# A change to a kernel

A Trainium2 kernel in Tile. Each change is traced through the code before it is run; then its result is given, and at the end why.

## The inputs

From the reference program:

~~~python
D_MODEL = 1024
BATCH = 1
SEQ = 1024
DEPTH = 1
ATT_HEAD_DIM = 64
D_ATT = D_MODEL // 2
N_ATT_HEADS = D_ATT // ATT_HEAD_DIM
D_CONV = D_MODEL // 2
N_CONV_GROUPS = 8
CONV_WIDTH = 31
Q_BLOCK = 128
LN_EPS = 1e-5
GATE_INIT_STD = 0.02
DEEPNORM_ALPHA = (2 * DEPTH) ** 0.25
DEEPNORM_BETA = (8 * DEPTH) ** -0.25
IN_WIDTHS = (D_ATT, D_ATT, D_ATT, D_ATT, D_CONV, D_CONV, D_CONV, D_MODEL, D_MODEL)
D_IN = sum(IN_WIDTHS)
_first_inputs = first_inputs
_narrow_inputs = first_inputs
DEPTH_2 = 2
NORM_EPS = 1e-5
N_EVEN = (DEPTH_2 + 1) // 2
N_ODD = DEPTH_2 // 2
POOL_WINDOWS = (2, 4, 8, 16)
N_POOL_GROUPS = len(POOL_WINDOWS)
POOL_WIDTH = D_MODEL
POOL_GC = POOL_WIDTH // N_POOL_GROUPS
CONV_WIDTH_2 = D_MODEL
CONV_K = 3
EVEN_WIDTH = POOL_WIDTH + CONV_WIDTH_2
EVEN_IN = POOL_WIDTH + 3 * CONV_WIDTH_2 + EVEN_WIDTH
HEAD_DIM = 64
N_HEADS = D_MODEL // HEAD_DIM
N_KV_HEADS = 2
GROUP = N_HEADS // N_KV_HEADS
ATTN_WIDTH = N_HEADS * HEAD_DIM
WINDOW = 128
CHUNK = 64
def setup_inputs(seed=0):
    out = dict(first_inputs(seed))
    for name, value in second_inputs(seed + 1).items():
        if name != "x":
            out[name + "_2"] = value
    for name, value in third_inputs(seed + 2).items():
        if name != "x":
            out[name + "_3"] = value
    return out
def setup_inputs(seed=0):
    import zlib
    import numpy as np
    out = dict(_drawn_inputs(seed))
    spreads = {}
    factors = {'b_out_odd_2': 8.0, 'conv_b_3': 2.735, 'ple_norm_w_3': 4.041}
    for name, (base, spread) in spreads.items():
        noise = np.random.default_rng([zlib.crc32(name.encode()), seed]).standard_normal(out[name].shape)
        drawn = base * np.exp(spread * noise) if base else spread * noise
        out[name] = __import__('jax').numpy.asarray(drawn.astype(out[name].dtype))
    for name, factor in factors.items():
        out[name] = (out[name] * factor).astype(out[name].dtype)
    return out
~~~

## The kernel

This version passes the check below. Parts that the changes do not touch are left out, as marked.

~~~python
import math
from contextlib import ExitStack, contextmanager
import numpy as np
import concourse.bass as bass
import concourse.tile as tile
from concourse import mybir
F32 = mybir.dt.float32
F32R = mybir.dt.float32r
BF16 = mybir.dt.bfloat16
I32 = mybir.dt.int32
AF = mybir.ActivationFunctionType
ALU = mybir.AluOpType
AX = mybir.AxisListType
PSUM = bass.MemoryType.PSUM
DRAM = bass.MemoryType.DRAM
S = 1024
D = 1024
HALF = 512
NEG = -1e30
ROUND = 12582912.0
TWO_PI = 2 * math.pi
def parts(x, bits):
    a = float(np.float32(math.floor(x * 2.0 ** bits) / 2.0 ** bits))
    b = float(np.float32(math.floor((x - a) * 2.0 ** (bits + 10)) / 2.0 ** (bits + 10)))
    return a, b, float(np.float32(x - a - b))
LN2 = parts(math.log(2.0), 10)
PI2 = parts(TWO_PI, 7)
def halves():
    return ((0, slice(0, HALF)), (1, slice(HALF, S)))
def half(h):
    return slice(h * HALF, (h + 1) * HALF)
class Act:
    def __init__(self, core, n, tag, pools):
        self.core, self.n, self.tag, self.pools, self.t = core, n, tag, pools, {}
# ... lines 35 to 40 left out
    def put(self, k, h, src, eng=None):
        self.core.split_into(src, *self.at(k, h), eng)
    def scaled(self, k, h, src, scale, early=None):
        hi, lo = self.at(k, h)
        nc = self.core.nc
        if early:
            t, a, b = early
            nc.scalar.activation(hi, t, AF.Identity, scale=a, bias=b)
# ... lines 49 to 51 left out
class Core:
    def __init__(self, ctx, tc, I):
        self.tc, self.nc, self.I = tc, tc.nc, I
        nc = self.nc
        self.cp = ctx.enter_context(tc.tile_pool(name="consts", bufs=1))
        self.wp = ctx.enter_context(tc.tile_pool(name="weights", bufs=3))
        self.pp = ctx.enter_context(tc.tile_pool(name="psum", bufs=4, space=PSUM))
        self.dp = ctx.enter_context(tc.tile_pool(name="spill", bufs=1, space=DRAM))
        self.uid = 0
        self.bg, self.rate, self.hooks, self.mark = [], 0, [], None
# ... lines 62 to 67 stand in the diff
        self.ones = self.cp.tile([128, 128], F32, name="ones")
        nc.gpsimd.memset(self.ones, 1.0)
        self.identb = self.cp.tile([128, 128], BF16, name="identb")
        nc.gpsimd.tensor_copy(self.identb, self.ident)
    def n(self, base):
        self.uid += 1
        return f"{base}_{self.uid}"
    @contextmanager
    def pool(self, name, bufs=1, side=None):
        with self.tc.tile_pool(name=name, bufs=bufs, side=side, reuse_waits="tile") as p:
            yield p
    def activation(self):
        return Act(self, 8, "y", self.ypools)
    def const(self, name, shape, dt=F32, pool=None):
        t = (pool or self.cp).tile(list(shape), dt, name=name)
        self.nc.sync.dma_start(t, self.I[name])
# ... lines 84 to 91 stand in the diff
        raw = self.wp.tile([128, a, b], F32, tag="wraw", name=self.n("wraw"), bufs=2)
        return [raw] + [self.wp.tile([128, a, b], F32R, tag=t, name=self.n(t)) for t in ("whi", "wlo")]
    def weight(self, src, a, b, eng=None):
        raw, hi, lo = self.weight_tiles(a, b)
# ... lines 96 to 102 left out
        ps = self.mm_bank()
        for i in range(n):
            nc.tensor.matmul(ps[:, 0:128], a, a, start=i == 0, stop=i == n - 1)
    def split_into(self, src, hi, lo, eng=None):
        self.nc.scalar.copy(hi, src)
        (eng or self.nc.gpsimd).tensor_sub(lo, src, hi.bitcast(F32))
    def mm3(self, ps, w, x, half, first=True, last=True, cols=slice(None)):
        hi, lo = w
        n, total = 0, 3 * x.n
        for k in range(x.n):
            xh, xl = x.at(k, half)
            for a, b in ((hi, xh), (hi, xl), (lo, xh)):
                ins = self.nc.tensor.matmul(ps, a[:, k, :], b[:, cols], start=first and n == 0, stop=last and n == total - 1).ins
# ... lines 116 to 124 left out
    def dense(self, srcs, x, evac, group=1):
        self.dense_list([(src, lambda hf, ps, i=i: evac(i, hf, ps)) for i, src in enumerate(srcs)], x, group)
    def dense_list(self, items, x, group=1):
        load = lambda its: [self.weight(src, x.n, 128) for src, _ in its]
        for g in range(0, len(items), group):
# ... lines 130 to 135 left out
            loaded = load(its)
            for h in range(2):
                for w, (_, evac) in zip(loaded, its):
                    self.one(w, x, h, evac)
    def dense_half(self, srcs, x, evac, h, cols=slice(0, HALF), eng=None):
        for i, src in enumerate(srcs):
            self.one(self.weight(src, x.n, 128, eng), x, h, lambda hf, ps, i=i: evac(i, ps), cols)
    def one(self, w, x, h, evac, cols=slice(0, HALF)):
        ps = self.mm_bank()[:, 0:cols.stop - cols.start]
        self.mm3(ps, w, x, h, cols=cols)
        evac(h, ps)
        self.tick()
    def tick(self):
        for _ in range(min(self.rate, len(self.bg))):
# ... lines 150 to 160 left out
    def act(self, out, in_, func, **kw):
        ins = self.nc.scalar.activation(out, in_, func, **kw).ins
        if self.pre is not None:
            self.after(ins, self.pre)
        self.users.append(ins)
# ... lines 166 to 177 left out
        for _ in range(3):
# ... lines 179 to 184 left out
    def exp(self, pool, x):
# ... lines 186 to 188 left out
        ts = nc.vector.tensor_scalar
# ... lines 190 to 200 left out
        ts(b, n, 127.0, 8388608.0, op0=ALU.add, op1=ALU.mult)
        nc.vector.tensor_mul(x, x, b.bitcast(F32))
    def score_bank(self):
        self.turn = (self.turn + 1) % 3
        return self.pp.tile([128, HALF], F32, tag="stat", name=self.n("stat"), bufs=1) if self.turn == 2 else self.aux_bank()
    def stat_bank(self):
        self.turn = (self.turn + 1) % len(self.stat_tags)
        tag = self.stat_tags[self.turn]
        return self.aux_bank() if tag == "aux" else self.pp.tile([128, HALF], F32, tag="stat", name=self.n("stat"), bufs=1)
    def col_sums(self, ps, at, accs, n=4):
# ... lines 211 to 215 left out
        ps = self.stat_bank()
# ... lines 217 to 219 left out
        row = pool.tile([128, n * 128], F32, tag=tag, name=self.n(tag), bufs=bufs)
# ... lines 221 to 223 left out
        ps = self.stat_bank()
# ... lines 225 to 228 left out
class Squares:
    def __init__(self, K, pool, n=HALF, tag="sq", bufs=2, key=0, engines=None):
        self.engines = engines or (K.nc.vector, K.nc.gpsimd)
        self.K, self.pool, self.n, self.tag, self.bufs, self.key, self.accs, self.count = K, pool, n, tag, bufs, key, [], 0
    def add(self, src, scale=1.0):
        K, nc = self.K, self.K.nc
# ... lines 235 to 244 left out
    def total(self):
        self.K.nc.vector.tensor_add(self.accs[0], self.accs[0], self.accs[1])
        return self.accs[:1]
class Norm:
    def __init__(self, K, tmp, y, gcol, eps, keys=(0, 1)):
        self.K, self.tmp, self.y, self.gcol, self.eps, self.keys = K, tmp, y, gcol, eps, keys
        self.acc, self.row = {}, {}
# ... lines 252 to 255 left out
    def scale(self, k, hf, src, early=None):
        self.y.scaled(k, hf, src, self.gcol[:, k:k + 1], early)
    def finish(self, hf):
        K = self.K
        self.row[hf] = K.spread(K.ypools[0], K.inverse_rms(self.tmp, self.acc[hf].total(), self.eps, D), "row")
def block1(K, hold, g0, then):
    nc, tc, I = K.nc, K.tc, K.I
    right = lambda st, name: st.enter_context(K.pool(name, side="right"))
    left = lambda st, name: st.enter_context(K.pool(name))
    w_in = I["w_in"]
    K.spill = {}
    K.tables("sigmoid_and_others")
    es1, ex = ExitStack(), ExitStack()
    p1, px = left(es1, "p1"), right(ex, "px")
    x = Act(K, 8, "x", (px, px))
    bin_ = p1.tile([128, 44], F32, name="b_in")
    with K.pool("pr") as pr:
        K.warm(37)
        K.first = [K.weight_tiles(8, 128) for _ in range(2)]
# ... lines 275 to 278 left out
        def put(ks, hf):
            for k in ks:
                raw = pr.tile([128, HALF], F32, name=f"xraw{k}{hf}")
                nc.sync.dma_start(raw, I["xT"][k][:, half(hf)])
                x.put(k, hf, raw, nc.vector)
        a, b = slice(0, 4), slice(4, 8)
        weight(0, a)
        put([0], 0)
        weight(1, a)
        put([1, 2, 3], 0)
        weight(0, b)
        weight(1, b)
        put(range(4, 8), 0)
        nc.gpsimd.dma_start(bin_, I["b_in"])
        put(range(8), 1)
    K.constants()
    mask = p1.tile([128, 128], BF16, name="attmaskb")
    v = p1.tile([128, 8, 512], F32, name="v")
    with K.pool("pa") as pa:
        nc.gpsimd.tensor_copy(mask, K.const("att_mask", (128, 128), pool=pa))
        projections(K, pa, bin_, x, v)
# ... lines 300 to 306 stand in the diff
    if True:
        pl = left(el, "pl")
        lng, lnb = K.const("ln_g", (128, 8), pool=pl), K.const("ln_b", (128, 8), pool=pl)
        with ExitStack() as em:
            pm = left(em, "pm")
            m = Act(K, 8, "m", (pm, pm))
            with K.pool("pz") as pz:
                merge(K, pm, pz, m, cz, az)
            ex.close()
            hp = right(hold, "h")
            h = [hp.tile([128, S], F32, name=f"h{e}") for e in range(8)]
# ... lines 318 to 325 left out
            nc.vector.tensor_reduce(bgm, bg2, axis=AX.X, op=ALU.add)
# ... lines 327 to 344 left out
            nc.vector.tensor_reduce(gsum, bb, axis=AX.X, op=ALU.add)
# ... lines 346 to 348 left out
            def finish(hf, engines=None):
                t = [a[:, half(hf)] for a in h]
                sg, rows = Squares(K, pl, bufs=4, key="g", engines=engines), []
                def center():
                    total = ln[hf].center(t, lambda e, a: sg.add(a, lng[:, e:e + 1]))
                    nc.vector.scalar_tensor_tensor(cross[hf], total, bgm, cross[hf], op0=ALU.mult, op1=ALU.add)
                def factors():
                    ps = K.stat_bank()
                    K.col_sums(ps, 0, ln[hf].sq.total())
                    K.col_sums(ps, 4, sg.total())
# ... lines 359 to 383 left out
        K.ypools[1] = right(hold, "yb")
        center, factors, scale, row = finish(1, (nc.vector, nc.vector))
        K.hooks, K.pinned = [center] + wait(5) + [factors] + wait(1) + [scale] + wait(2) + [row], True
        more = then(h, n0)
        K.pinned = False
# ... lines 389 to 391 left out
    def __init__(self, K, pool, dim, eps, n=HALF, bufs=2, engines=None):
        self.engines = engines
        self.K, self.pool, self.dim, self.eps, self.n, self.bufs, self.count = K, pool, dim, eps, n, bufs, 0
    def add(self, t, eng=None):
        K, nc = self.K, self.K.nc
# ... lines 397 to 405 left out
    def center(self, t, more=None):
        K, nc = self.K, self.K.nc
        row = K.stat_bank()[:, :self.n]
        K.in_turn(nc.tensor.matmul(row, K.ones, self.s, start=True, stop=True))
# ... lines 410 to 419 left out
def spilled(K, name, j, hs, t):
    if (name, j) not in K.spill:
        K.spill[name, j] = K.dp.tile([128, S], F32, name=K.n("sp_" + name))
    K.nc.sync.dma_start(K.spill[name, j][:, hs], t)
def projections(K, pa, bin_, x, v):
    nc, I = K.nc, K.I
# ... lines 426 to 450 left out
    K.rate = 4
    for j in range(4):
        conv_tile(j)
    for hf in range(2):
        ps = [K.mm_bank() for _ in range(2)]
# ... lines 456 to 460 left out
        for p, (_, evac) in zip(ps, items):
            evac(hf, p)
    K.dense_list(items[2:], x)
    for c in range(2):
        wa, wb = K.weight(I["w_v"][c, 0], 4, 256), K.weight(I["w_v"][c, 1], 4, 256)
        for tb in range(8):
            ps = K.mm_bank()
            n = 0
            for k in range(8):
                wh, wl = (wa, wb)[k // 4]
                xh, xl = x.at(k, tb // 4)
                ts = slice(tb % 4 * 128, (tb % 4 + 1) * 128)
# ... lines 473 to 489 left out
def conv_branch(K, pb):
# ... lines 491 to 494 left out
    def stretch(q):
        hs, ln, t = slice(q * Q, (q + 1) * Q), LayerNorm(K, pb, 512, 1e-5, Q, 1), []
        def load():
            for j in range(4):
                t.append(T("lnt", 4))
                nc.sync.dma_start(t[j], K.spill["conv", j][:, hs])
            for a in t:
                ln.add(a)
        def factor():
            ln.r = ln.factor()
        def gated(j):
# ... lines 506 to 514 left out
            nc.vector.reciprocal(g, g)
            nc.gpsimd.tensor_mul(z, z, g)
            spilled(K, "cz", j, hs, z)
        return [load, lambda: ln.center(t), factor] + [lambda j=j: gated(j) for j in range(4)]
    return [s for q in range(S // Q) for s in stretch(q)]
def attention1(K, pb, bin_, x, v, mask):
    nc, I = K.nc, K.I
    w_in = I["w_in"]
    b8 = pb.tile([128, 4], F32, name="b8")
    nc.vector.tensor_scalar_mul(b8, bin_[:, 0:4], 0.125)
    qk = {}
    def project(name, p):
        hi = pb.tile([128, S], F32R, tag=name + "h", name=K.n(name + "h"), bufs=2)
        lo = pb.tile([128, S], F32R, tag=name + "l", name=K.n(name + "l"), bufs=2)
        qk[name, p] = (hi, lo)
        def ev(_, hf, ps):
            hs = half(hf)
            f = pb.tile([128, HALF], F32, tag="qkf", name=K.n("qkf"), bufs=2)
            if name == "q":
                nc.scalar.activation(f, ps, AF.Identity, bias=b8[:, p:p + 1], scale=0.125)
            else:
                nc.scalar.activation(f, ps, AF.Identity, bias=bin_[:, 4 + p:5 + p])
            K.split_into(f, hi[:, hs], lo[:, hs])
        K.dense([w_in[p if name == "q" else 4 + p]], x, ev)
    def gate(i):
        def ev(_, hf, ps):
            t = pb.tile([128, HALF], F32, tag="gt", name=K.n("gt"), bufs=1)
            nc.scalar.activation(t, ps, AF.Identity, bias=bin_[:, 28 + i:29 + i])
# ... lines 543 to 546 left out
    K.bg += conv_branch(K, pb)
    late = []
    K.rate = 2
    for p in range(4):
# ... lines 551 to 554 left out
        (qh, ql), (kh, kl) = qk["q", p], qk["k", p]
        for n in range(8):
            tb = n if p < 3 else 7 - n
            with K.tc.high_priority(offset=2000):
                o = attention_step(K, pb, p, tb, qh, ql, kh, kl, v, mask, o if n % 4 else None)
                if n % 4 == 3:
                    hs = half(tb // 4)
                    zt = pb.tile([128, HALF], F32, tag="zt", name=K.n("zt"), bufs=1)
                    nc.sync.dma_start(zt, K.spill["za", p][:, hs])
                    nc.vector.tensor_mul(zt, o, zt)
                    if p < 3:
                        spilled(K, "az", p, hs, zt)
                    else:
                        late.append((tb // 4, zt))
            if n in fill:
                fill[n]()
    K.drain()
    def gated(c):
# ... lines 573 to 588 stand in the diff
def attention_step(K, pb, p, tb, qh, ql, kh, kl, v, mask, o):
    nc = K.nc
    L = (tb + 1) * 128
# ... lines 592 to 625 stand in the diff
            else:
                nc.vector.tensor_copy(wt[:, s0:s0 + ns, :], src)
        wts.append(wt)
    if o is None:
        o = K.mm_bank()
    oc = slice((tb % 4) * 128, (tb % 4) * 128 + 128)
    for sb in range(tb + 1):
        for hh in range(2):
            hd = 2 * p + hh
            nc.tensor.matmul(o[hh * 64:hh * 64 + 64, oc], v[:, sb, hd * 64:hd * 64 + 64], wts[hh][:, sb, :],
                             start=sb == 0, stop=sb == tb)
    return o
def merge(K, pm, pz, m, cz, az):
    nc, I = K.nc, K.I
    K.tables("sigmoid_and_others")
    b2 = K.const("b_conv_proj", (128, 8), pool=pm)
    for e in range(8):
# ... lines 643 to 645 left out
        ps = {}
        order = (1, 0) if e < 7 else (0, 1)
        for hf in order:
            ps[hf] = K.mm_bank()
            K.mm3(ps[hf], wc, cz, hf)
        for hf in order:
# ... lines 652 to 654 left out
            nc.sync.dma_start(ga, K.spill["g", e][:, hs])
            nc.sync.dma_start(gc, K.spill["g", 8 + e][:, hs])
# ... lines 657 to 659 left out
            K.mm3(psa, wa, az, hf)
            nc.vector.tensor_mul(ga, psa, ga)
            nc.vector.tensor_add(ga, ga, gc)
            m.put(e, hf, ga)
def even(K, h, norm, pe):
    nc, I = K.nc, K.I
    y, row = norm.y, norm.row
    win = I["w_in_even_2"]
    cw = K.const("conv_w_2", (128, 8, 3), pool=pe)
    psc = K.const("pool_scale_2", (128, 8), pool=pe)
    ic = K.const("pool_count", (128, 4, 16), pool=pe)
    row2, sz, wp, up = {}, {}, {}, {}
    def silu_z(j):
        def ev(hf, ps):
            if hf == 0 and j not in sz:
                sz[j] = pe.tile([128, S], F32, tag="sz", name=K.n("sz"), bufs=2)
# ... lines 676 to 762 left out
    third = ExitStack()
    sz[2] = third.enter_context(K.pool("pt", side="right")).tile([128, S], F32, name="sz2")
    early = [pool_in(0, i) for i in range(2)] + [silu_z(e) for e in range(3)]
    first = lambda hf: [K.one(K.weight(src, 8, 128), y, hf, ev) for src, ev in early]
    def rest(pm, s5):
# ... lines 768 to 774 left out
        third.close()
# ... lines 776 to 791 left out
def rope_tables(K, pool):
    nc, I = K.nc, K.I
    cs = pool.tile([128, S], F32, name="rope_c")
    sn = pool.tile([128, S], F32, name="rope_s")
    f = K.const("rope_freq", (128, 2), pool=pool)
    pi = pool.tile([128, S], I32, name="rope_i")
    nc.sync.dma_start(pi, I["positions_2"].to_broadcast([128, S]))
# ... lines 799 to 808 left out
    K.act(cs, cs, AF.Sin, scale=0.5)
# ... lines 810 to 812 left out
class Odd:
    def __init__(self, K, h, norm, po, pq, rope):
        nc = K.nc
        self.K, self.h, self.norm, self.po, self.pq, self.rope = K, h, norm, po, pq, rope
        self.bo = K.const("b_in_odd_2", (128, 18), pool=po)
        self.sink = K.const("attn_sinks_2", (128, 8, 2), pool=po)
        self.b8, self.bz = po.tile([128, 8], F32, name="bq8"), po.tile([128, 8], F32, name="bz")
        nc.vector.tensor_scalar_mul(self.b8, self.bo[:, 0:8], 0.125)
        nc.vector.tensor_scalar_mul(self.bz, self.bo[:, 10:18], 0.5)
        self.mask = po.tile([128, 4, 256], BF16, name="swmask")
        m32 = K.const("sw_mask", (128, 256), pool=pq)
        for i in range(4):
            nc.vector.tensor_copy(self.mask[:, i, :], m32)
        nc.vector.memset(self.mask[:, 0, 0:128], NEG)
        self.q, self.z, self.om = {}, {}, {}
    def linear(self, ps, hf, scale, b):
        f = self.pq.tile([128, HALF], F32, tag="f", name=self.K.n("f"), bufs=2)
        self.K.nc.vector.tensor_mul(f, ps, self.norm.row[hf])
        self.K.nc.scalar.activation(f, f, AF.Identity, scale=scale, bias=b)
        return f
    def gate(self, j):
        K, nc = self.K, self.K.nc
        def ev(hf, ps):
            if hf == 0:
                self.z[j] = self.po.tile([128, S], F32, tag="z", name=K.n("z"), bufs=2)
            z, b = self.z[j][:, half(hf)], self.bz[:, j:j + 1]
            t = self.pq.tile([128, HALF], F32, tag="zt", name=K.n("zt"), bufs=1)
            nc.vector.tensor_mul(z, ps, self.norm.row[hf])
            K.act(t, z, AF.Tanh, scale=0.5, bias=b)
# ... lines 842 to 844 left out
    def rotated(self, col, scale, b, tag, bufs, out, key):
        K, nc = self.K, self.K.nc
        swap = [i ^ 8 if i < 16 else i for i in range(32)]
        cs, sn = self.rope
        def ev(hf, ps):
            hs = half(hf)
            if hf == 0:
                out[key] = tuple(self.po.tile([128, S], F32R, tag=tag + c, name=K.n(tag + c), bufs=bufs) for c in "hl")
            f = self.linear(ps, hf, scale, b)
            sw = self.pq.tile([128, HALF], F32, tag="sw", name=K.n("sw"), bufs=1)
# ... lines 855 to 862 left out
    def values(self):
        K, nc = self.K, self.K.nc
        self.v = self.po.tile([128, 8, 128], F32, name="v_t")
        def ev(hf, ps):
            f = self.linear(ps, hf, 1.0, self.bo[:, 9:10])
            pt = K.tp_bank()
            for i in range(4):
                nc.tensor.transpose(pt[:, i * 128:(i + 1) * 128], f[:, i * 128:(i + 1) * 128], K.ident)
            nc.scalar.copy(self.v[:, 4 * hf:4 * hf + 4, :], pt.rearrange("p (a b) -> p a b", b=128))
        return K.I["w_in_odd_2"][9], ev
    def inputs(self):
        keys = self.rotated(8, 1.0, self.bo[:, 8:9], "k", 1, self.q, "k")
        self.K.dense_list([keys, self.values(), self.query(0), self.gate(0)], self.norm.y, group=4)
    def step(self, j, t0, o):
# ... lines 877 to 914 stand in the diff
            if hh:
                nc.scalar.copy(w[:, c:, :], src)
            else:
                nc.vector.tensor_copy(w[:, c:, :], src)
            ws.append(w)
        for i in range(2):
            tb = t0 + i
            bs = [b for b in range(2) if tb - 1 + b >= 0]
            for b in bs:
                for hh in range(2):
                    nc.tensor.matmul(o[hh * 64:hh * 64 + 64, tb % 4 * 128:(tb % 4 + 1) * 128],
                                     self.v[:, tb - 1 + b, hh * 64:hh * 64 + 64], ws[hh][:, 2 * i + b, :], start=b == bs[0], stop=b == 1)
    def pair(self, j, beside):
        K, nc = self.K, self.K.nc
        self.om[j] = K.dp.tile([128, S], F32, name=K.n("sp_om"))
        for tb in range(0, 8, 2):
            with K.tc.high_priority(offset=2000):
                if tb % 4 == 0:
                    o = K.mm_bank()
                self.step(j, tb, o)
            if tb // 2 in beside:
                beside[tb // 2]()
            if tb % 4 == 2:
                with K.tc.high_priority(offset=2000):
                    z = self.z[j][:, half(tb // 4)]
                    nc.vector.tensor_mul(z, o, z)
                    nc.sync.dma_start(self.om[j][:, half(tb // 4)], z)
def odd(K, h, norm, gf, g3):
    nc, I = K.nc, K.I
    y = norm.y
    with K.pool("po") as po:
        with K.pool("pq") as pq:
            rope = rope_tables(K, pq)
# ... lines 948 to 953 stand in the diff
                if j < 6:
                    beside[2] = one(a.gate(j + 1))
                a.pair(j, beside)
            late = a.gate(7)
            K.dense_list([late], y)
        with K.pool("tn2") as tn:
            n2 = Norm2(K, tn, None, gf, g3, 1e-5, 1e-6)
            bo = K.const("b_out_odd_2", (128, 8), pool=tn)
            m = K.activation()
            w = [I["w_out_odd_2"][e] for e in range(8)]
            def load(j, hf):
                t = tn.tile([128, HALF], F32, tag="omr", name=K.n("omr"), bufs=3)
                K.in_turn(nc.sync.dma_start(t, a.om[j][:, half(hf)]))
                m.put(j, hf, t, nc.vector)
# ... lines 968 to 971 left out
            def out(hf, es):
                K.dense_half([w[e] for e in es], m, lambda i, ps: ev(es[i], hf, ps), hf)
            def first():
                for j in range(8):
# ... lines 976 to 981 stand in the diff
            for k in range(8):
                n2.scale(k, 0, h[k][:, half(0)])
            n2.finish(0, h)
# ... lines 985 to 989 left out
class Norm2(Norm):
    def __init__(self, K, tmp, y, g1, g2, eps1, eps2):
        g12 = K.cp.tile([128, 8], F32, name="g12")
        K.nc.vector.tensor_mul(g12, g1, g2)
        super().__init__(K, tmp, y, g12, eps1, keys=(0, 0))
# ... lines 995 to 1002 left out
    def finish(self, hf, h):
        K, nc, tmp = self.K, self.K.nc, self.tmp
        ps = K.stat_bank()
        K.col_sums(ps, 0, self.acc[hf].total())
        K.col_sums(ps, 4, self.b[hf].total())
# ... lines 1008 to 1016 left out
        self.col[hf] = K.cp.tile([128, 4], F32, name=K.n("col"))
        nc.vector.tensor_mul(self.col[hf], r1, r2)
        self.row[hf] = K.spread(K.ypools[0], self.col[hf], "row")
        if hf:
            self.r1 = K.cp.tile([128, 4], F32, name="r1")
            nc.vector.tensor_copy(self.r1, r1)
        else:
            for step in self.store(h, hf, tmp, r1):
                step()
    def store(self, h, hf, pool, r1):
        K, nc = self.K, self.K.nc
        row1 = K.spread(pool, r1, "row1", bufs=1)
        def step(k):
            if hf == 0:
                self.x[k] = K.dp.tile([128, S], F32, name=K.n("sp_x"))
# ... lines 1032 to 1034 left out
        return [lambda k=k: step(k) for k in range(8)]
def block2(K, h, norm0, even_rest, ee, g1, gf, g3, s5):
    with K.pool("pe") as pm:
        fin = even_rest(pm, s5)
        ee.close()
# ... lines 1040 to 1049 left out
class S5:
    def __init__(self, K):
        self.K = K
# ... lines 1053 to 1057 left out
        K, nc = self.K, self.K.nc
# ... lines 1059 to 1070 left out
    def powers(self, pool, hb):
        K, nc, I = self.K, self.K.nc, self.K.I
# ... lines 1073 to 1079 left out
        def load(tp, name, shape):
            nc.sync.dma_start(part(tp, name, shape), I["s5_" + name][:, pairs])
            return t[name]
# ... lines 1083 to 1181 left out
    def batch(self, pool, hb, sb):
        K, nc = self.K, self.K.nc
        ps_, p0 = slice(sb * SB, (sb + 1) * SB), hb * 16 + sb * SB
        at = (p0 // 4, slice(None), slice(p0 % 4, p0 % 4 + SB))
# ... lines 1186 to 1188 left out
        def inject():
            g = big()
            self.cmul(pool, g[:, 0, :, 0:8], g[:, 1, :, 0:8], [wide(x, 8) for x in self.b], [deep(x[:, ps_, 7::-1]) for x in self.p], False)
            pt = K.tp_bank()
# ... lines 1193 to 1221 left out
        K, nc = self.K, self.K.nc
# ... lines 1223 to 1248 left out
    def recur(self, X, pool):
        nc, sh = self.K.nc, (128, 2, 2, 32)
        def step(c):
# ... lines 1252 to 1256 left out
    def outputs(self, X, U, pool, bt):
        K, nc = self.K, self.K.nc
# ... lines 1259 to 1261 left out
        L = pool.tile([128, 8, 128], F32, tag="s5L", name=K.n("s5L"), bufs=2)
# ... lines 1263 to 1284 left out
class SSD:
    def __init__(self, K, norm, store, pd, pc):
        self.K, self.norm, self.store, self.pd, self.pc = K, norm, store, pd, pc
        self.mixd, self.groups = {}, {}
    def constants(self):
        K, nc, pd = self.K, self.K.nc, self.pd
        self.tri, self.after = K.const("tri", (128, 128), pool=pd), K.const("after", (128, 128), pool=pd)
# ... lines 1292 to 1298 left out
        for hf in range(2):
            nc.gpsimd.tensor_scalar_mul(self.zc[:, 4 * hf:4 * hf + 4], self.norm.col[hf], 0.5)
    def times(self, tp):
        K, nc, I, pool = self.K, self.K.nc, self.K.I, self.pd
# ... lines 1303 to 1316 left out
        def steps():
            pt = K.tp_bank()
# ... lines 1319 to 1348 left out
    def conv_in(self, g, i):
        K, nc, pool, cw = self.K, self.K.nc, self.pc, self.cw
# ... lines 1351 to 1353 left out
        def ev(_, hf, ps):
            cp = cps[hf] = pool.tile([128, 4 + HALF], F32, tag="cp", name=K.n("cp"), bufs=2)
# ... lines 1356 to 1369 left out
    def to_time(self, src, dst, at):
        K, nc = self.K, self.K.nc
        for b in range(2):
            pt = K.tp_bank()
# ... lines 1374 to 1382 left out
    def rest(self, g, pool):
        K, nc, y = self.K, self.K.nc, self.norm.y
        sz = pool.tile([128, 8, 256], F32, tag="szt", name=K.n("szt"), bufs=2)
        wz = [K.weight(K.I["w_z_3"][g, i], 4, 256) for i in range(2)]
        for tb in range(8):
            ps = K.mm_bank()
            n = 0
            for k in range(8):
                wh, wl = wz[k // 4]
                xh, xl = y.at(k, tb // 4)
                ts = slice(tb % 4 * 128, (tb % 4 + 1) * 128)
# ... lines 1394 to 1398 left out
            t2 = pool.tile([128, 256], F32, tag="zth", name=K.n("zth"), bufs=2)
# ... lines 1400 to 1414 left out
        K, nc = self.K, self.K.nc
# ... lines 1416 to 1477 left out
    def turned(self, g, b, i):
        K, sz = self.K, self.groups[g][3]
        pt = K.tp_bank()
# ... lines 1481 to 1484 left out
        K, nc, e = self.K, self.K.nc, 2 * g + i
# ... lines 1486 to 1494 left out
def block3(K, h, norm, s5, out):
    nc, I = K.nc, K.I
    y, row = norm.y, norm.row
# ... lines 1498 to 1503 left out
    with K.pool("sd") as pd, K.pool("sc") as pc:
        dt = []
        def evz(e, hf, ps):
            z = pc.tile([128, 4 + HALF], F32, tag="cp", name=K.n("zt"), bufs=2)[:, 0:HALF]
# ... lines 1508 to 1516 left out
        with K.pool("s5") as ps5:
# ... lines 1518 to 1520 left out
            with K.pool("s5u", side="right") as pu:
                X = None
# ... lines 1523 to 1545 left out
                X = ps5.tile([128, 2, 32, 128], F32, name="s5X")
# ... lines 1547 to 1598 left out
    nc, I = K.nc, K.I
# ... lines 1600 to 1602 left out
    for hf, hs in halves():
        for e in range(8):
            t = pc.tile([128, 4 + HALF], F32, tag="cp", name=K.n("gy"), bufs=2)[:, 0:HALF]
# ... lines 1606 to 1616 left out
        K.act(t, ps, AF.Tanh, scale=0.5, bias=bg[:, e:e + 1])
# ... lines 1618 to 1622 left out
    for hf in range(2):
# ... lines 1624 to 1633 left out
def last(K, h, norm, mixd, mb, mad, out):
    nc, I = K.nc, K.I
    gp, gf = K.const("ple_norm_w_3", (128, 8), pool=K.cp), K.const("final_norm_w_3", (128, 8), pool=K.cp)
    K.tables("sigmoid_and_others")
    with K.pool("la") as pl:
# ... lines 1639 to 1641 left out
        pa = Act(K, 2, "pa", (pl, pl))
        def load(src, put):
            t = T("ld", 4)
            nc.sync.dma_start(t, src)
            put(t)
        ma = K.activation()
        n3 = Norm(K, pl, K.activation(), gp, 1e-6, keys=(0, 0))
        def both(e, hf, ps, square):
# ... lines 1650 to 1653 left out
        for hf in range(2):
            for e in range(6 * hf):
                load(mixd[e][:, half(hf)], lambda t: mb.put(e, hf, t, nc.vector))
            K.dense_half([I["w_out_3b"][e] for e in range(8)], mb, lambda e, ps: both(e, hf, ps, False), hf)
        for hf in range(2):
            for e in range(8):
                load(mad[e][:, half(hf)], lambda t: ma.scaled(e, hf, t, 0.125))
            K.dense_half([I["w_out_3a"][e] for e in range(8)], ma, lambda e, ps: both(e, hf, ps, True), hf)
# ... lines 1662 to 1664 left out
            for k in range(2):
                load(I["pT_3"][k][:, half(hf)], lambda t: pa.put(k, hf, t, nc.vector))
        acc, wp = {}, {}
        def ple(e, hf, ps):
# ... lines 1669 to 1675 left out
            pp = K.mm_bank()
            K.mm3(pp, (wh[:, i:i + 2, :], wl[:, i:i + 2, :]), pa, hf)
            nc.vector.tensor_mul(t, pp, t)
# ... lines 1679 to 1685 left out
        for hf in range(2):
            K.dense_half([I["w_ple_gate_3"][e] for e in range(8)], n3.y, lambda e, ps: ple(e, hf, ps), hf)
            with K.tc.high_priority(offset=3000):
                r = K.spread(pl, K.inverse_rms(pl, acc[hf].total(), 1e-6, D), "frow")
                for e in range(8):
                    o = h[e][:, half(hf)]
                    (nc.gpsimd if e in (0, 3, 6) else nc.vector).tensor_mul(o, o, r)
                    (nc.sync, nc.scalar)[e % 2].dma_start(out[e * 128:(e + 1) * 128, half(hf)], o)
def tiles(w):
    k, e = w.shape
    return np.ascontiguousarray(w.reshape(k // 128, 128, e // 128, 128).transpose(2, 1, 0, 3))
def cols(v):
    return np.ascontiguousarray(np.asarray(v).reshape(-1, 128).T)
def rep(v):
    return np.ascontiguousarray(np.broadcast_to(np.asarray(v).reshape(1, -1), (128, np.asarray(v).size)))
def host1(a):
    w = np.asarray(a["w_in"])[0]
    r = {}
    r["xT"] = np.ascontiguousarray(np.asarray(a["x"])[0].T.reshape(8, 128, 1024))
    r["w_in"] = tiles(w)
    r["b_in"] = cols(a["b_in"][0])
    r["b_v"] = rep(np.asarray(a["b_in"])[0, 1024:1536])
    wv = w[:, 1024:1536].reshape(2, 4, 128, 2, 256)
    r["w_v"] = np.ascontiguousarray(wv.transpose(3, 0, 2, 1, 4))
    r["conv_w"] = np.ascontiguousarray(np.asarray(a["conv_w"])[0].reshape(31, 4, 128).transpose(2, 1, 0))
    for n in ("conv_b", "conv_ln_g", "conv_ln_b", "b_conv_proj", "ln_g", "ln_b"):
        r[n] = cols(a[n][0])
    wa, wc = tiles(np.asarray(a["w_att_proj"])[0]), tiles(np.asarray(a["w_conv_proj"])[0])
    r["w_ac"] = np.ascontiguousarray(np.concatenate([wa, wc], axis=2))
    r["w_out"] = tiles(np.asarray(a["w_out"])[0])
    t, s = np.arange(128)[:, None], np.arange(128)[None]
    r["att_mask"] = np.where(s < t, 0.0, -1e30).astype(np.float32)
    r["ident"] = np.eye(128, dtype=np.float32)
    return r
def host2(a):
    r = {}
    g = lambda n: np.asarray(a[n])
    for i in range(2):
        r[f"norm_g_2_{i}"] = cols(g("norm_g_2")[i])
    r["final_norm_g_2"] = cols(g("final_norm_g_2"))
    r["w_in_even_2"] = tiles(g("w_in_even_2")[0])
    w = g("w_pool_2")[0].reshape(2, 2, 2, 128, 2, 128)
    r["w_pool_2"] = np.ascontiguousarray(w.transpose(0, 3, 1, 4, 2, 5).reshape(2, 128, 8, 128))
    r["pool_scale_2"] = cols(g("pool_scale_2")[0])
    r["conv_w_2"] = np.ascontiguousarray(g("conv_w_2")[0].reshape(3, 8, 128).transpose(2, 1, 0))
    r["w_out_even_2"] = np.stack([tiles(g("w_out_even_2")[0][q * 512:(q + 1) * 512]) for q in range(4)])
    order = np.concatenate([np.r_[j * 64:(j + 1) * 64, (8 + j) * 64:(9 + j) * 64] for j in range(8)])
    wcols = np.concatenate([order, np.arange(1024, 1280), 1280 + order])
    r["w_in_odd_2"] = tiles(g("w_in_odd_2")[0][:, wcols])
    r["b_in_odd_2"] = cols(g("b_in_odd_2")[0][wcols])
    r["attn_sinks_2"] = np.ascontiguousarray(rep(g("attn_sinks_2")[0].reshape(2, 8).T).reshape(128, 8, 2))
    r["w_out_odd_2"] = tiles(g("w_out_odd_2")[0][order])
    r["b_out_odd_2"] = cols(g("b_out_odd_2")[0])
    r["positions_2"] = g("positions_2").reshape(1, 1024)
    cnt = [[1.0 / min(t + 1, 2 << k) for t in range(16)] for k in range(4)]
    r["pool_count"] = rep(np.array(cnt, np.float32)).reshape(128, 4, 16)
    inv = np.power(np.float32(500000.0), -np.arange(0, 16, 2, dtype=np.float32) / np.float32(16)).astype(np.float32)
    f = np.zeros((128, 2), np.float32)
    for p in range(128):
        d = p % 64
        if d < 16:
            f[p] = inv[d % 8], (-1.0 if d < 8 else 1.0)
    r["rope_freq"] = f
    i, j = np.arange(128)[:, None], np.arange(256)[None]
    diff = i + 128 - j
    r["sw_mask"] = np.where((diff >= 0) & (diff < 128), 0.0, -1e30).astype(np.float32)
    return r
def host3(a):
    r = {}
    g = lambda n: np.asarray(a[n + "_3"])[0]
    w = g("w_in")
    keep = np.r_[0:2048, 3072:5120]
    r["w_in_3"] = tiles(w[:, keep])
    wz = w[:, 2048:3072].reshape(2, 4, 128, 4, 256)
    r["w_z_3"] = np.ascontiguousarray(wz.transpose(3, 0, 2, 1, 4))
    r["w_dt_3"] = np.ascontiguousarray(w[:, 5120:].reshape(8, 128, 16).transpose(1, 0, 2))
    st = lambda v: np.ascontiguousarray(v.reshape(32, 2, 64, *v.shape[2:]).transpose(1, 2, 0, *range(3, v.ndim + 1)).reshape(128, 32, *v.shape[2:]))
# ... lines 1763 to 1766 left out
    r["s5_steps"] = rep(np.arange(1, 9, dtype=np.float32))
    r["s5_D_3"], r["s5_b_glu_3"] = cols(g("s5_D")), cols(g("s5_b_glu"))
    r["w_glu_3"] = tiles(g("s5_w_glu"))
    r["conv_w_3"] = np.ascontiguousarray(g("conv_w").reshape(4, 16, 128).transpose(2, 1, 0))
# ... lines 1771 to 1780 left out
    r["w_ple_proj_3"] = np.ascontiguousarray(wp.reshape(2, 4, 128, 2, 128).transpose(0, 2, 1, 3, 4).reshape(2, 128, 8, 128))
    r["pT_3"] = np.ascontiguousarray(np.asarray(a["p_3"])[0, 0].T.reshape(2, 128, 1024))
    i, j = np.arange(128)[:, None], np.arange(128)[None]
    r["tri"] = (i <= j).astype(np.float32)
    r["after"] = (i > j).astype(np.float32)
    return r
def program(nc, tc, I, out):
    with ExitStack() as es:
        K = Core(es, tc, I)
        g0 = K.cp.tile([128, 8], F32, name="g0")
        nc.gpsimd.dma_start(g0, I["norm_g_2_0"])
        ee = ExitStack()
        def then(h, norm):
            K.tables("silu_and_others")
            return even(K, h, norm, ee.enter_context(K.pool("pf", side="right")))
        h, n0, more = block1(K, es, g0, then)
        g1 = K.const("norm_g_2_1", (128, 8))
        gf, g3 = K.const("final_norm_g_2", (128, 8)), K.const("norm_w_3", (128, 8))
# ... lines 1799 to 1801 left out
def kernel(**inputs):
# ... lines 1803 to 1808 left out
    I = {n: nc.dram_tensor(n, v.shape, mybir.dt.from_np(v.dtype), kind="ExternalInput").ap() for n, v in arrays.items()}
    out = nc.dram_tensor("out", (D, S), F32, kind="ExternalOutput").ap()
# ... lines 1811 to 1814 left out
~~~

## The check

Each version is built for the chip and then run in the instruction-level simulator with its race detector on. The run must end, and the outputs must be finite and agree with the reference within bounds. A version can fail by a data race, a semaphore race, a deadlock, NaN or inf, wrong values, a read of memory that it has not written, or a refusal by the build. The simulator fills memory that was never written with NaN and refuses most reads of bytes that still belong to an earlier tile. Tile gives a tile its slot at its first write; tiles of one tag take their slots in the order in which the code first writes them, while other ready work may be reordered; a deadlock over slots is found when the kernel is built.

## Change 1, to the kernel above

~~~diff
--- before.py
+++ after.py
@@ -62,6 +62,9 @@
         self.pin, self.turned, self.pinned = None, None, False
         self.pre, self.users = None, []
         self.turn, self.stat_tags = 0, ("stat", "aux")
+        self.two = None
+        self.banks()
+        ctx.callback(lambda: self.two.close())
     def constants(self):
         nc = self.nc
         self.ident = self.const("ident", (128, 128))
@@ -84,8 +87,20 @@
         return t
     def mm_bank(self):
         return self.pp.tile([128, HALF], F32, tag="mm", name=self.n("mm"), bufs=3)
+    def banks(self):
+        if self.two:
+            self.two.close()
+        self.two = ExitStack()
+        self.ap = self.two.enter_context(self.tc.tile_pool(name=self.n("banks"), bufs=1, space=PSUM, reuse_waits="tile"))
     def aux_bank(self):
-        return self.pp.tile([128, HALF], F32, tag="aux", name=self.n("aux"), bufs=2)
+        return self.ap.tile([128, HALF], F32, tag="aux", name=self.n("aux"), bufs=2)
+    def pair_bank(self):
+        return self.ap.tile([128, 2, HALF], F32, tag="pair", name=self.n("pair"), bufs=1)
+    def masked(self, ps, mask, start, stop):
+        lower, upper = slice(0, 64), slice(64, 128)
+        for n, order in enumerate(((lower, upper), (upper, lower))):
+            for o, r in zip(ps, order):
+                self.nc.tensor.matmul(o, self.identb[r, :], mask[r], start=start and n == 0, stop=stop and n == 1)
     def tp_bank(self):
         return self.pp.tile([128, HALF], F32, tag="tp", name=self.n("tp"), bufs=2)
     def weight_tiles(self, a, b):
@@ -300,7 +315,9 @@
     with K.pool("pb") as pb:
         K.tables("natural_log_exp_and_others")
         K.stat_tags = "stat",
+        K.banks()
         cz, az = attention1(K, pb, bin_, x, v, mask)
+        K.banks()
     es1.close()
     K.stat_tags = "stat", "aux"
     el = ExitStack()
@@ -573,16 +590,17 @@
         a = Act(K, 4, None, None)
         a.t = {(j, hf): x.t[2 * j + hf, c] for j in range(4) for hf in range(2)}
         return a
-    def load(a, name, j, tag):
-        t = pb.tile([128, S], F32, tag=tag, name=K.n("ld"), bufs=4)
-        nc.sync.dma_start(t, K.spill[name, j])
-        for hf in (1, 0):
-            a.put(j, hf, t[:, half(hf)], nc.vector)
+    def load(a, name, n, tag):
+        for j in range(n):
+            if j % 2 == 0:
+                t2 = pb.tile([128, 2, S], F32, tag=tag, name=K.n("ld"), bufs=2)
+            t = t2[:, j % 2]
+            nc.sync.dma_start(t, K.spill[name, j])
+            for hf in (1, 0):
+                a.put(j, hf, t[:, half(hf)], nc.vector)
     cz, az = gated(0), gated(1)
-    for j in range(4):
-        load(cz, "cz", j, "e")
-    for j in range(3):
-        load(az, "az", j, "z")
+    load(cz, "cz", 4, "e")
+    load(az, "az", 3, "z")
     for hf, t in late:
         az.put(3, hf, t, nc.vector)
     return cz, az
@@ -592,34 +610,37 @@
     ts = slice(tb * 128, (tb + 1) * 128)
     rev = slice(L - 1, None, -1)
     wts = []
+    rows = [slice(hh * 64, hh * 64 + 64) for hh in range(2)]
+    z2 = pb.tile([128, 2, S], F32, tag="z", name=K.n("z"), bufs=2)
+    e2 = pb.tile([128, 2, S], F32, tag="e", name=K.n("e"), bufs=2)
+    nch = 1 if L <= 512 else 2
+    step = (L // 128 + nch - 1) // nch * 128
+    for c0 in range(0, L, step):
+        n = min(step, L - c0)
+        ps = K.pair_bank()
+        diag = c0 + n == L
+        for i, (a, b) in enumerate(((qh, kh), (qh, kl), (ql, kh))):
+            for hh, r in enumerate(rows):
+                nc.tensor.matmul(ps[:, hh, :n], a[r, ts], b[r, c0:c0 + n], start=i == 0, stop=i == 2 and not diag)
+        if diag:
+            K.masked([ps[:, hh, n - 128:n] for hh in range(2)], mask, False, True)
+        nc.scalar.copy(z2[:, :, c0:c0 + n], ps[:, :, :n])
+    z, e = z2[:, :, :L], e2[:, :, :L]
+    nc.vector.tensor_scalar_min(e, z, 40.0)
+    K.act(e, e, AF.Exp)
+    K.act(e, e, AF.Ln, bias=1.0)
+    nc.vector.tensor_tensor(e, e, z, op=ALU.max)
     for hh in range(2):
-        rows = slice(hh * 64, hh * 64 + 64)
-        z = pb.tile([128, S], F32, tag="z", name=K.n("z"), bufs=4)
-        e = pb.tile([128, S], F32, tag="e", name=K.n("e"), bufs=4)
-        nch = 1 if L <= 512 else 2
-        step = (L // 128 + nch - 1) // nch * 128
-        for c0 in range(0, L, step):
-            n = min(step, L - c0)
-            ps = K.aux_bank()
-            diag = c0 + n == L
-            for i, (a, b) in enumerate(((qh, kh), (qh, kl), (ql, kh))):
-                nc.tensor.matmul(ps[:, :n], a[rows, ts], b[rows, c0:c0 + n], start=i == 0, stop=i == 2 and not diag)
-            if diag:
-                nc.tensor.matmul(ps[:, n - 128:n], K.identb, mask, start=False, stop=True)
-            nc.scalar.copy(z[:, c0:c0 + n], ps[:, :n])
-        nc.vector.tensor_scalar_min(e[:, :L], z[:, :L], 40.0)
-        K.act(e[:, :L], e[:, :L], AF.Exp)
-        K.act(e[:, :L], e[:, :L], AF.Ln, bias=1.0)
-        nc.vector.tensor_tensor(e[:, :L], e[:, :L], z[:, :L], op=ALU.max)
-        nc.vector.tensor_tensor_scan(e[:, rev], e[:, rev], e[:, rev], 0.0, op0=ALU.add, op1=ALU.bypass)
-        nc.vector.tensor_sub(z[:, :L], z[:, :L], e[:, :L])
-        K.act(z[:, :L], z[:, :L], AF.Exp)
+        nc.vector.tensor_tensor_scan(e2[:, hh, rev], e2[:, hh, rev], e2[:, hh, rev], 0.0, op0=ALU.add, op1=ALU.bypass)
+    nc.vector.tensor_sub(z, z, e)
+    K.act(z, z, AF.Exp)
+    for hh in range(2):
         wt = pb.tile([128, 8, 128], F32, tag="wt", name=K.n("wt"), bufs=3)
         for s0 in range(0, tb + 1, 4):
             ns = min(4, tb + 1 - s0)
             pt = K.tp_bank()
             for i in range(ns):
-                nc.tensor.transpose(pt[:, i * 128:(i + 1) * 128], z[:, (s0 + i) * 128:(s0 + i + 1) * 128], K.ident)
+                nc.tensor.transpose(pt[:, i * 128:(i + 1) * 128], z2[:, hh, (s0 + i) * 128:(s0 + i + 1) * 128], K.ident)
             src = pt[:, :ns * 128].rearrange("p (a b) -> p a b", b=128)
             if hh == 0:
                 nc.scalar.copy(wt[:, s0:s0 + ns, :], src)
@@ -877,38 +898,42 @@
         K, nc, po, mask = self.K, self.K.nc, self.po, self.mask
         (qh, ql), (kh, kl) = self.q[j], self.q["k"]
         ws = []
+        rows = [slice(hh * 64, hh * 64 + 64) for hh in range(2)]
+        ps = K.pair_bank()
+        sc = ps.rearrange("p h (a b) -> p h a b", a=2)
+        K.masked([ps[:, hh] for hh in range(2)], mask[:, 0:2, :] if t0 == 0 else mask[:, 2:4, :], True, False)
+        for i in range(2):
+            tb = t0 + i
+            k0 = max(tb - 1, 0)
+            c = 256 - (tb + 1 - k0) * 128
+            for n, (a, b) in enumerate(((qh, kh), (qh, kl), (ql, kh))):
+                for hh, r in enumerate(rows):
+                    nc.tensor.matmul(sc[:, hh, i, c:], a[r, tb * 128:(tb + 1) * 128], b[r, k0 * 128:(tb + 1) * 128],
+                                     start=False, stop=i == 1 and n == 2)
+        sk = self.sink[:, j, :].unsqueeze(2).to_broadcast([128, 2, 2])
+        m = po.tile([128, 4, 2, 2], F32, tag="m", name=K.n("m"), bufs=4)
+        top, low, own, total = (m[:, i] for i in range(4))
+        nc.vector.tensor_reduce(top, sc, axis=AX.X, op=ALU.max)
+        nc.vector.tensor_tensor(top, top, sk, op=ALU.max)
+        nc.vector.tensor_scalar_mul(low, top, -1.0)
+        nc.vector.tensor_sub(own, sk, top)
+        K.act(own, own, AF.Exp)
+        p = [po.tile([128, 2, 256], F32, tag="p", name=K.n("p"), bufs=3) for _ in range(2)]
         for hh in range(2):
-            r = slice(hh * 64, hh * 64 + 64)
-            ps = K.score_bank()
-            sc = ps.rearrange("p (a b) -> p a b", a=2)
-            nc.tensor.matmul(ps, K.identb, mask[:, 0:2, :] if t0 == 0 else mask[:, 2:4, :], start=True, stop=False)
             for i in range(2):
-                tb = t0 + i
-                k0 = max(tb - 1, 0)
-                c = 256 - (tb + 1 - k0) * 128
-                for n, (a, b) in enumerate(((qh, kh), (qh, kl), (ql, kh))):
-                    nc.tensor.matmul(sc[:, i, c:], a[r, tb * 128:(tb + 1) * 128], b[r, k0 * 128:(tb + 1) * 128],
-                                     start=False, stop=i == 1 and n == 2)
-            sk = self.sink[:, j, hh:hh + 1].to_broadcast([128, 2])
-            m = po.tile([128, 8], F32, tag="m", name=K.n("m"), bufs=6)
-            nc.vector.tensor_reduce(m[:, 0:2], sc, axis=AX.X, op=ALU.max)
-            nc.vector.tensor_tensor(m[:, 0:2], m[:, 0:2], sk, op=ALU.max)
-            nc.vector.tensor_scalar_mul(m[:, 2:4], m[:, 0:2], -1.0)
-            nc.vector.tensor_sub(m[:, 4:6], sk, m[:, 0:2])
-            K.act(m[:, 4:6], m[:, 4:6], AF.Exp)
-            p = po.tile([128, 2, 256], F32, tag="p", name=K.n("p"), bufs=3)
+                K.act(p[hh][:, i, :], sc[:, hh, i, :], AF.Exp, bias=m[:, 1, hh, i:i + 1], accum_out=m[:, 3, hh, i:i + 1])
+        nc.vector.tensor_add(total, total, own)
+        nc.vector.reciprocal(total, total)
+        for hh in range(2):
             for i in range(2):
-                K.act(p[:, i, :], sc[:, i, :], AF.Exp, bias=m[:, 2 + i:3 + i], accum_out=m[:, 6 + i:7 + i])
-            nc.vector.tensor_add(m[:, 6:8], m[:, 6:8], m[:, 4:6])
-            nc.vector.reciprocal(m[:, 6:8], m[:, 6:8])
-            for i in range(2):
-                nc.vector.tensor_scalar_mul(p[:, i, :], p[:, i, :], m[:, 6 + i:7 + i])
+                nc.vector.tensor_scalar_mul(p[hh][:, i, :], p[hh][:, i, :], m[:, 3, hh, i:i + 1])
+        for hh in range(2):
             pt = K.tp_bank()
             for i in range(2):
                 for b in range(2):
                     if t0 + i + b > 0:
                         c = (2 * i + b) * 128
-                        nc.tensor.transpose(pt[:, c:c + 128], p[:, i, b * 128:(b + 1) * 128], K.ident)
+                        nc.tensor.transpose(pt[:, c:c + 128], p[hh][:, i, b * 128:(b + 1) * 128], K.ident)
             w = po.tile([128, 4, 128], F32, tag="pt", name=K.n("pt"), bufs=4)
             c = 1 if t0 == 0 else 0
             src = pt[:, c * 128:].rearrange("p (a b) -> p a b", b=128)
@@ -948,6 +973,7 @@
             K.tables("exp_and_others")
             a = Odd(K, h, norm, po, pq, rope)
             a.inputs()
+            K.banks()
             one = lambda item: lambda: K.dense_list([item], y)
             for j in range(7):
                 beside = {0: one(a.query(j + 1))}
@@ -976,6 +1002,7 @@
                     load(j, 0)
                 out(0, (0, 1, 2))
             a.pair(7, {2: first})
+            K.banks()
             K.hooks = [lambda j=j: load(j, 1) for j in range(8)]
             out(0, (3, 4, 5, 6, 7))
             n2.y = K.activation()
~~~

### Trace

1. The diff, hunk by hunk.
- `Core.__init__`: opens a second PSUM pool `self.ap` through `banks()`, closed by a callback.
- `banks`, `aux_bank`, `pair_bank`, `masked`: tag "aux" moves to `ap`; new tag "pair" `[128, 2, 512]` F32, bufs=1; the mask is added by four K=64 matmuls.
- `block1`: `K.banks()` before and after `attention1`.
- `load` in `attention1`: tags "e" and "z" become `[128, 2, S]`, bufs=2.
- `attention_step`: both heads go into one pair tile; `z2`, `e2` are `[128, 2, S]`, bufs=2.
- `Odd.step`: pair tile, `m` as `[128, 4, 2, 2]`, two "p" tiles taken together with bufs=3.
- `odd`: `K.banks()` after `a.inputs()` and after `a.pair(7, ...)`.

2. PSUM space. `pp` holds mm 3 + tp 2 + stat 1 = 6 banks. `ap` holds aux (2 banks) or pair (2 × 2048 B = 2 banks). That is 8 of 8, and 10 if one `ap` instance sees both tags. Does `aux_bank` run in a period that also uses `pair_bank`?
- First period: `K.stat_tags = "stat",` precedes `K.banks()`, so `turn = (turn + 1) % 1 = 0` and `stat_bank` returns "stat" for the conv-branch LayerNorm. `K.drain()` empties `K.bg` before the second `K.banks()`. `attention_step` no longer calls `aux_bank`.
- Second period: `stat_tags` is ("stat", "aux"). The printed callers are `a.query`, `a.gate`, `first` (`load`, `out(0, (0, 1, 2))`), which take `mm_bank`; `Odd.step` itself takes `tp_bank` beside its pair tile. `n2.finish(0, h)`, with `K.stat_bank()`, comes after the closing `K.banks()`. `score_bank` loses its printed caller.
- The evacuation `ev` of `out` and the tail of `rotated` are left out.
On the printed lines the total stays at 8.

3. Pool nesting. `banks()` closes and reopens a PSUM pool while SBUF pools `pb`, `po`, `pq` are open. Within PSUM the order is stack-like: `pp` is entered first, `ap` sits above it, and `ctx.callback` is registered after `pp`, so it unwinds before `pp`. The new pool reuses the two banks with `reuse_waits="tile"`, so its first writer waits for the earlier tile's release.

4. `attention_step` scores, loop bounds.
- tb=0: L=128, step=128, c0=0, n=128, diag.
- tb=3: L=512, nch=1, n=512.
- tb=4: L=640, step=(5+1)//2·128=384; chunks (0,384), (384,256 diag).
- tb=7: L=1024, step=(8+1)//2·128=512; two chunks of 512.
Each `ps[:, hh, :n]` stays inside bank hh. `start=i == 0` fires once per bank, and by the Trainium skill, PSUM — Partial Sum Buffer, that flag clears written-bits only in the bank holding the output; the two groups do not clear each other.

5. Row tiles and banks in `masked`. The same page warns that TensorE writes from different row tiles into one bank must be synchronised by software. The score matmuls alternate rows 0:64 → bank 0 and rows 64:128 → bank 1. `masked` issues:
- n=0: lower → bank 0, upper → bank 1;
- n=1: upper → bank 0, lower → bank 1.
Can matmul 3 (upper, bank 0) overlap matmul 1 (lower, bank 0)? Matmul 2 lies between them on the upper tile, so 3 follows 2 on that tile, and the Trainium skill, TensorE: Matmul & The Clock Gate, states that matmuls start and end in program order; 1 ends before 2 ends. Matmul 4 (lower, bank 1) against 2 (upper, bank 1): 3 lies between on the upper tile and writes bank 0, while 4 may start a few ns after 3. Matmul 3 occupies the upper tile only after 2 has streamed, so 4 starts after 2's streaming; only the drain could overlap. In `Odd.step` the next matmul (lower, bank 0) follows 4 on the lower tile, which started after 3; the one after (upper, bank 1) follows 3 on the upper tile but is separated from 4 only by a lower-tile matmul, which gives the same pattern. The ordering is arranged so that adjacent matmuls of different tiles always target different banks. No semaphore backs it; this remains a possible conflict, not a certain one.

6. Mask values. `identb[r, :]` is `[64, 128]`, `mask[r]` starts on the same partition. Lower gives rows 0..63 of the mask and zeros below, upper gives rows 64..127; the sum over both is the mask in each bank. In `attention_step` `start=False` adds onto columns whose bits the score matmuls set. In `Odd.step` n=0 has `start=True` and writes all 128 partitions × 512 columns (zeros included), n=1 accumulates. For t0=0, i=0: k0=0, c=128, columns 0:128 keep NEG from `memset(self.mask[:, 0, 0:128], NEG)`. Every column of `sc` is written before `tensor_reduce`.

7. Reads of the pair tile. `nc.scalar.copy(z2[:, :, c0:c0 + n], ps[:, :, :n])` spans two banks, which the Trainium skill, Advanced Engine Details and Errata, allows on trn2. The chunks cover `z2[:, :, :L]`; `e2[:, :, :L]` is first written by `tensor_scalar_min`. The scan runs per head on `e2[:, hh, rev]`, so no carry crosses heads. The transposes read columns below (tb+1)·128 = L. With bufs=1 the second chunk waits for the copy, which depends on nothing later.

8. `load` slots. Tags "e", "z": 2 × 8 KiB = 16 KiB each, equal to the former 4 × 4 KiB. cz: j=0,1 in the first tile, j=2,3 in the second; az: j=0,1, then j=2 with `t2[:, 1]` never read. Each `a.put` reads `t2[:, j % 2]` after its own DMA, and the tiles release once split into the `x.t` buffers.

9. `Odd.step` statistics. `top = m[:, 0]` is `[128, 2, 2]` as (head, i), matching the X-reduce of `sc` `[128, 2, 2, 256]`. `sk` broadcasts `sink[:, j, hh]` over i, as before. `tensor_reduce` has one PSUM input. `total = m[:, 3]` is written by four `accum_out` writes, all before `tensor_add(total, total, own)`. `bias=m[:, 1, hh, i:i + 1]` is `low`, a `[128, 1]` fp32 operand. SBUF for "m": 4 × 64 B, small.

10. Tag "p", bufs=3, two per step. Step 0 takes slots A, B; step 1 takes C and needs A. A releases after step 0's transposes for hh=0, which need `reciprocal(total)` of step 0 and a "tp" bank only. Step 1's pair tile waits on step 0's activations, which need A and B, already held. Tag "pt" (bufs=4) holds two per step until the output matmuls on `o`. No cycle forms, including j=7 where `first` runs between steps on "mm" banks (o plus one of 3).

11. Weighing. No fault is certain on the printed lines. Ranked possibilities: a bank conflict flagged between row tiles in `masked` (step 5); a build refusal should an unprinted `stat_bank` call open "aux" beside "pair" (step 2). The riskiest new access is `matmul(o, self.identb[r, :], mask[r], ...)`; the line `enumerate(((lower, upper), (upper, lower)))` keeps neighbouring tiles on different banks. The forecast is a pass.

Verdict before the run: it passes the check (chance of passing: 62 in 100).

### Result

The version failed with a data race.

~~~text
PsumBankConflict: PSUM bank conflict (core 0): PE WRITE(pair_220_1983) and the earlier PE WRITE(pair_220_1983) both use PSUM bank 6, partitions 0-31, and nothing orders them: the earlier instruction is PE instruction #1319 and engine PE is only synchronized with PE instructions through #1298. PSUM collision: two Tensor Engine matmuls from different row tiles (stationary operands at SBUF partitions 0 and 64, tiling mode 64x128) write the same PSUM bank quadrant (partitions 0-127 and 0-127) without ordering. The PE array runs different row tiles of one tiling mode concurrently; on trn2 this is NRT error 1004 (PSUM_COLLISION) at 4 or more fp32 columns per matmul and silently wrong sums at 1-2 columns.
Prior Instruction I-1990 :  PE Matmult out=[dt.float32@pair_220_1983_set:[[1024, 128], [1, 128]]] in=[dt.bfloat16@attmaskb_244_set:[[128, 64], [1, 128]], dt.bfloat16@identb_242_set:[[128, 64], [1, 128]]] start_tensor_calc=False stop_tensor_calc=False tile_size=(64, 128) tile_position=(0, 0) ldweights=False 
Current Instruction I-1992 :  PE Matmult out=[dt.float32@pair_220_1983_set:[[1024, 128], [1, 128]]] in=[dt.bfloat16@attmaskb_244_set+8192:[[128, 64], [1, 128]], dt.bfloat16@identb_242_set+8192:[[128, 64], [1, 128]]] start_tensor_calc=False stop_tensor_calc=True tile_size=(64, 128) tile_position=(64, 0) ldweights=False 
~~~

## Trying a fix

Step 5 names this conflict, matmuls 1 and 3 of `masked`: I-1990 (PE #1319, tile_position (0, 0)) and I-1992 (tile_position (64, 0)) both write bank 6 of pair_220_1983. PE is synchronized only through #1298. One 128-row matmul per bank removes the mixture for both callers.

~~~diff
--- before.py
+++ after.py
@@ -98,8 +98,6 @@
         return self.ap.tile([128, 2, HALF], F32, tag="pair", name=self.n("pair"), bufs=1)
     def masked(self, ps, mask, start, stop):
-        lower, upper = slice(0, 64), slice(64, 128)
-        for n, order in enumerate(((lower, upper), (upper, lower))):
-            for o, r in zip(ps, order):
-                self.nc.tensor.matmul(o, self.identb[r, :], mask[r], start=start and n == 0, stop=stop and n == 1)
+        for o in ps:
+            self.nc.tensor.matmul(o, self.identb, mask, start=start, stop=stop)
     def tp_bank(self):
         return self.pp.tile([128, HALF], F32, tag="tp", name=self.n("tp"), bufs=2)
~~~

Each bank now sees one 64-row tile for its head's scores and one full 128-row mask matmul, the mixture that the passing kernel already used. Flags and mask values stay the same, and both callers are covered. PSUM stays at 8 banks, and no tile is added. The build already accepted the pools. The second period, with the new `Odd.step` layout, has not yet run in the simulator and carries the remaining risk. Chance of passing: 85 in 100.

The patched version passed the check.

The run confirms the repair in the simulator, and no second fault appeared, in `Odd.step` either. The patched version was not run on a chip. The patch cures the fault: no pair bank is written by both 64-row tiles any more. It gives up one part of the change, the mask in four 64-row matmuls, which becomes two 128-row ones; the shared pair bank and the paired heads stay.

## Why change 1 failed

The Trainium skill, PSUM — Partial Sum Buffer, says that different row tiles must not access one bank at the same time and that software must order them. Before the change each bank tile took scores from one head's 64 rows, and the mask came as one full 128-row matmul on `K.identb`. The two 64-row tiles therefore never met in one bank without an order.

On a chip an overlap at 128 columns gives error 1004. Whether the matmul in between prevents that overlap is not run.

The trace in hindsight. Step 5 asked about the exact pair, "Can matmul 3 (upper, bank 0) overlap matmul 1 (lower, bank 0)?", and cited the right rule. It then answered with timing: "1 ends before 2 ends". It took program order plus one matmul in between for ordering. It noted "No semaphore backs it" and still rated the conflict only possible. The missing order can be read from the printed code, because nothing in `masked` makes matmul 3 wait for matmul 1.

Step 11's remark that the order "keeps neighbouring tiles on different banks" is true but closes nothing, because the rule is not limited to neighbours.

The second suspicion, "aux" beside "pair", is not a fault: the patched version leaves the `K.banks()` calls as they were, and it was built and passed. The counts in steps 2, 4 and 8 recount correctly.

To carry over. When a change splits matmuls into row tiles, list for each PSUM bank and 32-partition quadrant which start partitions of the stationary operand write it. Writes from two row tiles of one tiling mode to one bank and quadrant, with neither a wait for the earlier to complete nor an explicit drain before the later, are an unordered pair, even with another matmul issued in between.
